# A change to a kernel

A Trainium2 kernel in raw Bass. Each change is traced through the code before it is run; then its result is given, and at the end why.

## The inputs

From the reference program:

~~~python
D_MODEL = 1024
BATCH = 1
SEQ = 256
DEPTH = 2
FOURIER_WIDTH = D_MODEL // 2
FOURIER_GROUPS = 4
CONV_WIDTH = D_MODEL // 2
CONV_KERNEL = 31
HEAD_DIM = 64
N_Q_HEADS = D_MODEL // HEAD_DIM
N_KV_HEADS = N_Q_HEADS // 4
WINDOW = 128
BLOCK = 128
ROPE_THETA = 10000.0
N_EXPERTS = 16
EXPERT_FF = D_MODEL
CAPACITY_FACTOR = 2
EPS = 1e-6
N_EVEN = (DEPTH + 1) // 2
N_ODD = DEPTH // 2
F32 = jnp.float32
D_FF = 2816
Q_BLOCK = 128
N_BRANCH = 3
SB_HEADS = 8
SB_HD = 64
MLA_HEADS = 8
MLA_NOPE = 64
MLA_ROPE = 32
MLA_V = 64
MLA_Q_LORA = 256
MLA_KV_LORA = 128
NSA_HEADS = 8
NSA_GROUPS = 2
NSA_REP = NSA_HEADS // NSA_GROUPS
NSA_HD = 64
CMP_LEN = 32
CMP_STRIDE = 16
CMP_HIDDEN = 128
SLC_LEN = 64
SLC_TOPK = 16
SLC_Q_CHUNK = 64
WIN = 512
FORCE_SCORE = 1e3
NEG_INF = -1e30
SB_W = SB_HEADS * SB_HD
NSA_KV_W = NSA_GROUPS * NSA_HD
N_IN = sum(IN_SIZES)
_drawn_inputs = setup_inputs
def setup_inputs(seed=0):
    out = dict(first_inputs(seed))
    for name, value in second_inputs(seed + 1).items():
        if name != "x":
            out[name + "_2"] = value
    return out
def setup_inputs(seed=0):
    import zlib
    import numpy as np
    out = dict(_drawn_inputs(seed))
    spreads = {}
    factors = {'mix_norm_g': 7.908,
     'ffn_norm_g': 4.654,
     'conv_b': 5.565,
     'conv_ln_g': 8.0,
     'conv_ln_b': 8.0,
     'attn_sink': 8.0,
     'router_b': 8.0,
     'mla_q_norm_2': 8.0,
     'mla_kv_norm_2': 5.108,
     'mla_qk_gain_q_2': 8.0,
     'mla_qk_gain_k_2': 8.0,
     'nsa_q_gain_2': 8.0,
     'nsa_k_gain_2': 8.0}
    for name, (base, spread) in spreads.items():
        noise = np.random.default_rng([zlib.crc32(name.encode()), seed]).standard_normal(out[name].shape)
        drawn = base * np.exp(spread * noise) if base else spread * noise
        out[name] = __import__('jax').numpy.asarray(drawn.astype(out[name].dtype))
    for name, factor in factors.items():
        out[name] = (out[name] * factor).astype(out[name].dtype)
    return out
~~~

## The kernel

This version passes the check below. Parts that the changes do not touch are left out, as marked.

~~~python
import itertools
import math
import numpy as np
import concourse.bass as bass
from concourse import mybir
from concourse.alu_op_type import AluOpType as ALU
F32 = mybir.dt.float32
I32 = mybir.dt.int32
F32R = mybir.dt.float32r
ACT = mybir.ActivationFunctionType
AX = mybir.AxisListType
P = 128
S = 256
TT = S // P
D = 1024
KT = D // P
EPS = 1e-6
NEG = -1e30
# ... lines 19 to 26 left out
CONV_N = S + CONV_K // 2 + 1
SPARE = CONV_N // 2 + 1 - P
HD = 64
# ... lines 30 to 32 left out
SLOT = 2048
N_SLOT = 13
LENT = 6
# ... lines 36 to 42 stand in the diff
    def __init__(self, nc, name, keys):
        self.name, self.sem, self.n = name, nc.alloc_semaphore("s_" + name), 0
        self.place = {key if type(key) is tuple else (key,): i + 1 for i, key in enumerate(keys)}
    def at(self, *key):
        key = key[0] if len(key) == 1 and type(key[0]) is tuple else key
        return self.sem, self.place[key]
    def inc(self, *key):
        key = key[0] if len(key) == 1 and type(key[0]) is tuple else key
        self.n += 1
        assert self.place[key] == self.n, (self.name, key, self.place[key], self.n)
        return self.sem, 1
class Line:
    def __init__(self, nc, name):
        self.sem, self.n, self.now = nc.alloc_semaphore("s_own_" + name), 0, None
    def own(self):
        self.n += 1
        self.now = (self.sem, self.n)
        return self.sem, 1
    def ev(self, event, *key):
        step = event.inc(*key)
        self.now = event.at(*key)
        return step
def keys(*dims):
    return list(itertools.product(*[range(d) if type(d) is int else d for d in dims]))
def run(steps):
    for _ in steps:
# ... lines 69 to 72 left out
        for st in list(streams):
# ... lines 74 to 102 left out
    causal = np.where(i[None, :] <= i[:, None], 0.0, NEG)
# ... lines 104 to 113 left out
    cos, sin = _rope(np.arange(S), 32)
    c["cos64"], c["sin64"] = _tiles(cos), _tiles(sin)
    cos, sin = _rope(np.arange(S), 16)
    c["cos32"], c["sin32"] = _tiles(cos), _tiles(sin)
    ends = np.arange(16) * 16 + 31
    cos, sin = _rope(ends, 32)
# ... lines 120 to 137 left out
    out, at = {}, 0
# ... lines 139 to 175 left out
    scale = np.where(np.arange(P + SPARE) % (CONV_N // 2) == 0, 1.0, 2.0) / CONV_N
# ... lines 177 to 191 left out
def build(nc, A, consts, n_col, n_row):
    T, V, C, G, Y = nc.tensor, nc.vector, nc.scalar, nc.gpsimd, nc.sync
# ... lines 194 to 196 left out
    ring_sb = sb("ring", N_SLOT, SLOT)
    x = sb("x", TT, D)
    xn_at = -(-nc.sbuf_base // 32) * 32
    xn = sb("xn", TT, D)
# ... lines 201 to 209 left out
    off, at = {}, 0
# ... lines 211 to 214 left out
    col_off, _ = _offsets(COLS)
    row_off, _ = _offsets(ROWS)
# ... lines 217 to 222 left out
    psum = nc.alloc_psum_tensor("psum", [P, 8, 512], F32)
# ... lines 224 to 230 left out
    def K(name):
        a, n = off[name]
        return const_sb[:, a:a + n]
# ... lines 234 to 236 left out
    def row(name, a=0, n=None):
        o, full = row_off[name]
        return row_sb[:, o + a:o + a + (n or full - a)]
# ... lines 240 to 245 left out
        def __init__(self, plain, rounded, size, at=0):
            self.plain, self.rounded, self.size, self.top = plain, rounded, size, at
        def take(self, *shape, rounded=False):
            a, n = self.top, int(np.prod(shape))
            self.top += n
            assert self.top <= self.size, self.top
            return shaped((self.rounded if rounded else self.plain)[:, a:a + n], shape)
# ... lines 253 to 261 left out
    def wide(ap, n):
        return ap.unsqueeze(1).broadcast_to([ap.shape[0], n, ap.shape[1]])
    def deep(ap, n):
        return ap.unsqueeze(2).broadcast_to([ap.shape[0], ap.shape[1], n])
    def even_odd(v):
        return v.rearrange("p (a b) -> p b a", b=2)
# ... lines 268 to 271 left out
    def halves(v):
        return v.rearrange("p (b a) -> p b a", b=2)
# ... lines 274 to 290 left out
    sp_off, _ = _offsets(SPECTRUM)
# ... lines 292 to 294 left out
    at_.ang, at_.r, at_.cos, at_.sin = r.take(TT, 32), r.take(TT, 32), r.take(TT, 32), r.take(TT, 32)
    at_.kdup, at_.v = r.take(TT, 4, 2, HD), r.take(TT, 4 * HD)
    at_.qT, at_.kT, at_.oT = r.take(8, S), r.take(4, S), r.take(8, S)
# ... lines 298 to 305 left out
    at_.t1, at_.t2 = r.take(8, 32), r.take(8, 32)
# ... lines 307 to 328 left out
    ff.silu, ff.hid, ff.sums = a.take(S), a.take(2, S), a.take(2, S)
    for call in range(1, 4):
        cut_bufs[("ff", call)] = cut_bufs[("ff", 0)]
    mx = Space()
    a = arena_from(0)
    cut_bufs[("mi", 0)] = cut_bufs[("mi", 1)] = [(a.take(SLOT, rounded=True), a.take(SLOT, rounded=True)) for _ in range(2)]
    mx.hT_high, mx.hT_low = a.take(KT, S, rounded=True), a.take(KT, S, rounded=True)
    a, r = arena_from(0), lent_from(0)
# ... lines 337 to 346 stand in the diff
    mx.gates = r.take(TT, 24)
    mark_sb = r.top
    mx.sqT, mx.skT, mx.sv = r.take(4, S), r.take(4, S), r.take(TT, 512)
    mx.z, mx.sp = r.take(2, 3 * P), r.take(2, 3 * P)
    mx.cT, mx.qm, mx.km = a.take(3, S), a.take(TT, 768), a.take(TT, 8, 96)
    mx.mt1, mx.mt2 = a.take(TT, 8, 16), a.take(TT, 8, 16)
    mx.kv5 = mx.kv.rearrange("p t (a b c) -> p t a b c", a=2, b=2)
    r = lent_from(mark_sb)
    mx.bufs = [(r.take(4, S), r.take(2, 4, P), r.take(32)) for _ in range(2)]
    a = arena_from(mark_prep)
    mx.qT, mx.kT = a.take(4, S), a.take(4, S)
    mark_nsa = a.top
    e = Room(early_f, None, EARLY)
    mx.TB, mx.hsb, mx.hTs = e.take(32, 2, 16), e.take(P), e.take(2, 32)
    mx.kc, mx.vc, mx.kcT = e.take(HD), e.take(HD), e.take(32)
    mx.ct1, mx.ct2, mx.rr = e.take(32), e.take(32), e.take(HD)
    mx.qn, mx.kd = a.take(TT, 512), a.take(TT, 4, 2, HD)
    mx.nt1, mx.nt2 = a.take(8, 32), a.take(8, 32)
    a = arena_from(mark_nsa)
    mx.E, mx.pT = a.take(8, 32), a.take(8, P)
    a, r = arena_from(mark_o), lent_from(3 * TT * D)
    mx.y, mx.prod = a.take(TT, D), a.take(2, 512)
    a = arena_from(mark_mla)
    cut_bufs[("mo", 0)] = cut_bufs[("mo", 1)] = [(a.take(SLOT, rounded=True), a.take(SLOT, rounded=True)) for _ in range(2)]
    mx.oT_high, mx.oT_low = r.take(3, 4, S, rounded=True), r.take(3, 4, S, rounded=True)
    r = lent_from(3 * TT * D)
    mx.yT_high, mx.yT_low = r.take(KT, S, rounded=True), r.take(KT, S, rounded=True)
    class E:
        pass
    E.inputs, E.cols_in = nc.alloc_semaphore("s_inputs"), nc.alloc_semaphore("s_cols_in")
    E.ident_in, E.x_in = nc.alloc_semaphore("s_ident_in"), nc.alloc_semaphore("s_x_in")
    E.cond_a = Event(nc, "cond_silu", keys(1))
    E.cond_v = Event(nc, "cond", ["zero", 0])
    E.mod_slice = Event(nc, "mod_products", keys(4, 12))
    E.mod_part = Event(nc, "mod_parts", keys(4))
    E.gate_part = Event(nc, "gate_parts", keys(4))
    E.mod_cols = Event(nc, "mod_columns", [(m, c) for m in range(4) for c in range(2 if m == 2 else 1)])
    E.mod_biased = Event(nc, "mod_biased", [(m, c) for m in range(4) for c in range(2 if m == 2 else 1)])
    E.mod_gate = Event(nc, "mod_gate", [(m, n) for m in (0, 1, 3) for n in range(2)])
    E.gate_out = Event(nc, "gate_rows", [(m, n) for m in (0, 1, 2, 3) for n in range(2)])
    E.spread_v, E.spread_p = Event(nc, "spread_wide", keys(1)), Event(nc, "spread_products", keys(1))
    split_shift, split_gain, routed = (0, 2), (5, 6, 7, 8, 9, 10), (1, 3)
    E.x_new = Event(nc, "x_new", keys(11, (0, "half", 1)))
    E.norm_act = Event(nc, "norm_act", keys(11, ("sqrt0", "x0", "sqrt1", "x1")))
    E.norm_r0 = Event(nc, "norm_r0", keys(11))
    E.norm_dve = Event(nc, "norm_dve", keys(11, ("tail", "r1", "x1")))
    E.hT_pe = Event(nc, "hT_turned", [(u, k) for u in range(11) if u != 4 for k in range(KT)])
    E.hT_act = Event(nc, "hT_act", [(u, k) for u in range(4) for k in range(KT) if k % 2])
    E.hT_high = Event(nc, "hT_high", [(u, k) for u in range(11) if u in split_shift + split_gain for k in range(KT)])
    E.hT_dve = Event(nc, "hT_dve", [(u, k) for u in range(11) if u != 4 for k in range(KT) if u not in routed or k % 2 == 0])
    E.gained = Event(nc, "gained", keys(4))
    E.hT_whole = Event(nc, "hT_whole", [(u, k) for u in (6, 9) for k in (0, 4, 5, 6, 1, 2, 3, 7)])
    E.hT_sum = Event(nc, "hT_sum", [(u, k) for u in split_shift for k in range(0, KT, 2)])
# ... lines 400 to 402 left out
    E.cut_high, E.cut_low = Event(nc, "cut_high", pieces), Event(nc, "cut_low", pieces)
    final = {(st, c, n - 1) for st, c, n in stages if st != "mi"} | {("mo", c, p) for c in range(2) for p in (1, 3, 5)}
    products = {"fc": 6, "at": 6, "ff": FT, "mi": 9, "mo": 0}
    E.cut_used = Event(nc, "cut_multiplied", [(st, c, p) for st, c, n in stages for p in range(products[st], n)
                                              if (st, c, p) not in final])
    E.rows = Event(nc, "rows_product", [(st, c, p, b) for st, c, n in stages for p in range(n) if (st, c, p) in final
                                        for b in range(4)])
    E.fc_pe = Event(nc, "fc_pe", ["gate0", "gate1", "value0", "value1", "taps", ("f", 0), ("f", 1), "ahead", ("f", 2), ("f", 3), *[("back", j) for j in range(4)],
                                    "mean"] + [("ch", g) for g in range(4)] + ["var"] + [("seq", g) for g in range(4)])
    E.fc_act = Event(nc, "fc_act", [("sig", n) for n in range(TT)] + ["w", "wx"] + [("uf", n) for n in range(4)] +
                     [("conv", n) for n in range(4)] + [("mid", g) for g in range(4)] + [("std", 0)] + [("yf", g) for g in range(4)] +
                     [(s, n) for n in range(4) for s in ("silu", "yc")])
    E.fc_dve = Event(nc, "fc_dve", [("glu", n) for n in range(TT)] + ["gw"] +
                     [("cen", 0), ("sq", 0), ("var", 0)] + [("norm", n) for n in range(4)] + [("yf", g) for g in range(4)] +
                     [("yc", n) for n in range(4)])
# ... lines 418 to 463 left out
                                  [("z", 0)] + [(s, m) for n in range(4) for s, m in (("suffix", n), ("z", n + 1), ("pv", n)) if m < 4]])
    E.sb_w = Event(nc, "sb_w", keys(2, 4))
# ... lines 466 to 481 stand in the diff
    E.cs_dve = Event(nc, "cmp_probs", keys(2, TT, ("sub", "p", "pT", "o")))
    E.o_high, E.o_low = Event(nc, "o_high", keys(2, 3)), Event(nc, "o_low", keys(2, 3))
# ... lines 484 to 526 left out
    LOW_W, GATE_W = 416, 24
# ... lines 528 to 665 left out
    def tensor_program():
# ... lines 667 to 1158 left out
        def mla_prepare(l):
            yield
            T.wait_ge(*E.ml_dve.at(l, "low"))
            for k in range(3):
                for t in range(TT):
                    i = tp(psum[:, 4 + k, t * P:(t + 1) * P], mx.low[:, t, k * P:(k + 1) * P])
                i.then_inc(*E.ml_pe.inc(l, ("c", k)))
            T.wait_ge(*E.ml_dve.at(l, ("c", 2)))
            slot, *landed = got["uq", l]
            T.wait_ge(*landed)
            for t in range(TT):
# ... lines 1170 to 1176 stand in the diff
                    i.then_inc(*E.ml_pe.inc(l, ("q", turn)))
            yield
            slot, *landed = got["ukv", l]
            T.wait_ge(*landed)
# ... lines 1181 to 1187 stand in the diff
            left = {5: E.ml_act.at(l, ("v", 1)), 6: E.ml_act.at(l, ("v", 2)), 7: E.ml_act.at(l, ("v", 3))}
# ... lines 1189 to 1199 stand in the diff
                    T.wait_ge(*left[turn - 3])
                    for t in range(TT):
                        i = tp(psum[0:96, 4 + turn % 3, t * P:(t + 1) * P], v4[:, t, h, :])
                    i.then_inc(*E.ml_pe.inc(l, (dst, h)))
                    left[turn] = E.ml_act.at(l, (dst, h)) if h % 2 else E.ml_dve.at(l, (dst, h))
# ... lines 1205 to 1207 left out
        def compress(l):
            yield
            for c in range(2):
# ... lines 1211 to 1221 left out
                mm(psum[:, 7, c * 32:(c + 1) * 32], mx.hsb, K("stack"), True, True).then_inc(*E.cm_pe.inc(l, ("turn", c)))
# ... lines 1223 to 1226 left out
            for c in range(2):
                at = 1536 + c * HD
                i = mm(psum[0:32, 7, (1 + c) * HD:(2 + c) * HD], mx.hTs[:, c, :], slot[:, at:at + HD], True, True)
# ... lines 1230 to 1240 stand in the diff
                if k >= 3:
                    T.wait_ge(*(E.ns_act.at(l, ("T", k - 3)) if (k - 3) % 2 else E.ns_dve.at(l, ("T", k - 3))))
                for t in range(TT):
                    src = mx.qn[:, t, k * P:(k + 1) * P] if k < 4 else mx.kd[:, t, k - 4].rearrange("p a d -> p (a d)")
                    i = tp(psum[:, 4 + k % 3, t * P:(t + 1) * P], src)
                i.then_inc(*E.ns_pe.inc(l, k))
            T.wait_ge(*E.ns_act.at(l, ("T", 5)))
# ... lines 1248 to 1277 left out
        def mixer(l):
# ... lines 1279 to 1315 left out
            filled = [0]
            def fillers():
                for n in range(8):
                    slots = [got["fill", l, n, s] for s in range(2)]
                    for t in range(TT):
                        if n + t:
                            T.wait_ge(*(E.filled.at(l, n, 0) if t else E.filled.at(l, n - 1, 1)))
                        for s, (slot, *landed) in enumerate(slots):
                            if t == 0:
                                T.wait_ge(*landed)
                            for k in range(4):
                                i = mm(psum[:, 7, :], hT[:, s * 4 + k, t * P:(t + 1) * P], slot[:, k * 512:(k + 1) * 512],
                                       s + k == 0, s * 4 + k == KT - 1)
                                if k == 3:
                                    i.then_inc(*E.fill.inc(l, n, t, s))
                                if k % 2 and s + k < 4:
                                    yield
# ... lines 1333 to 1346 stand in the diff
            weave(fill, STEPS_B[0], (attention(mla_units, 8 + 12 * l, [(0, 1)], [2], 3, mx.bufs), STEPS_B[1]), (nsa_all(), STEPS_B[2]))
            T.wait_ge(*E.o_out.at(8 + 12 * l + 3))
            T.wait_ge(*E.cs_dve.at(l, 1, "o"))
            weave(fill, STEPS_C, (attention(nsa_units, 12 + 12 * l, bufs=mx.bufs), 1))
            run(fill)
# ... lines 1352 to 1385 left out
    at_units = [dict(
        heads=range(4 * hg, 4 * hg + 4), t=t, keys=2, mask=K("mask_lo" if t == 0 else "mask_hi"), scale=HD ** -0.5,
        sink=row("attn_sink", 4 * hg, 4),
        q=lambda h: at_.qT[64 * (h % 2):64 * (h % 2) + 64, h // 2, :],
        k=lambda h: at_.kT[64 * (h % 2):64 * (h % 2) + 64, h // 4, :],
        v=lambda h, kt: at_.v[:, kt, (h // 4) * HD:(h // 4 + 1) * HD],
        out=at_.oT[:, 2 * hg:2 * hg + 2, t * P:(t + 1) * P],
# ... lines 1393 to 1399 stand in the diff
        heads=range(4 * hg, 4 * hg + 4), t=t, keys=t + 1, mask=causal[t], scale=HD ** -0.5, add=True,
        gate=mx.gates[:, t, 8 + 8 * br + 4 * hg:12 + 8 * br + 4 * hg],
        q=lambda h: mx.qT[64 * (h % 2):64 * (h % 2) + 64, h // 2, :],
        k=lambda h, br=br: mx.kT[64 * (h % 2):64 * (h % 2) + 64, 2 * br + h // 4, :],
        v=lambda h, kt, br=br: mx.kv5[:, kt, br, 1, (h // 4) * HD:(h // 4 + 1) * HD],
        out=mx.oT[:, 2, 2 * hg:2 * hg + 2, t * P:(t + 1) * P]) for hg in range(2) for br in range(2) for t in range(TT)]
    def scalar_program():
        def af(out, a, f, **kw):
            return C.activation(out, a, f, **kw)
# ... lines 1409 to 1556 left out
        def experts(layer, ahead):
# ... lines 1558 to 1575 left out
            for n in (1, 3):
                C.wait_ge(*E.rt_pe.at(layer, ("first", n)))
                for j, k in enumerate((n, n + 4)):
                    i = af(m.xg[:, 0, k, :], psum[:, 2 + n, j * P:(j + 1) * P], ACT.Identity, scale=gain_col[:, k:k + 1],
                           bias=mods[1][:, k:k + 1])
# ... lines 1581 to 1583 left out
            for g in range(N_GRP):
# ... lines 1585 to 1590 left out
                if g == 0:
                    for k in range(1, KT, 2):
                        C.wait_ge(*E.rt_pe.at(layer, ("gather", k)))
                        af(m.xg[:, 1:N_GRP, k, :], psum[:, 4 + k % 4, 0:3 * P].rearrange("p (g c) -> p g c", g=3), ACT.Identity,
                           scale=gain_col[:, k:k + 1], bias=mods[1][:, k:k + 1]).then_inc(*act.ev(E.rt_act, layer, ("xg", k)))
                if layer + g == 0:
# ... lines 1597 to 1602 left out
                    af(at_.cos, at_.r, ACT.Sin).then_inc(*act.ev(E.at_act, "cos"))
                    C.preload_act_table(ACT.Silu)
        def attention(units, base, score_banks=((0, 1), (2, 3)), turn_banks=(4, 5), out_bank=6, bufs=None, late=None, after=None):
            def front(u, n):
                probs, _, st = bufs[n % 2]
                w = u["keys"] * P
# ... lines 1609 to 1616 stand in the diff
                if n >= 2:
                    C.wait_ge(*E.pv.at(base + n - 2))
                for kt in range(u["keys"]):
                    C.wait_ge(*E.turned.at(base + n, kt))
                    src = psum[:, turn_banks[kt % len(turn_banks)], :].rearrange("p (j c) -> p j c", j=4)
                    af(PT[:, kt, :, :], src, ACT.Copy).then_inc(*act.ev(E.probs_T, base + n, kt))
# ... lines 1623 to 1636 left out
        def windowed():
            high, low = mix_parts
# ... lines 1639 to 1646 left out
            def turned(i, b):
                k = at_turns[i]
                C.wait_ge(*E.at_turn.at(i))
                dst = at_.qT[:, k, :] if k < 8 else at_.kT[:, k - 8, :]
                af(dst, psum[:, b, 0:S], ACT.Copy).then_inc(*act.ev(E.at_odd, i // 2))
# ... lines 1652 to 1693 left out
        def stick_breaking(l):
            for n in range(4):
# ... lines 1696 to 1703 left out
                af(mx.z, mx.z, ACT.Exp).then_inc(*act.ev(E.sb_w, l, n))
                if n < 3:
# ... lines 1706 to 1730 stand in the diff
                        C.wait_ge(*E.ml_pe.at(l, (key, h)))
                        af(dst[0:96, h, :], psum[0:96, 4 + turn % 3, 0:S], ACT.Copy).then_inc(*act.ev(E.ml_act, l, (key, h)))
# ... lines 1733 to 1735 left out
        def compress(l):
# ... lines 1737 to 1744 left out
            gelu(0)
            summed(1)
# ... lines 1747 to 1761 stand in the diff
                dst = mx.qT[:, k, :] if k < 4 else mx.kT[:, k - 4, :]
                af(dst, psum[:, 4 + k % 3, 0:S], ACT.Copy).then_inc(*act.ev(E.ns_act, l, ("T", k)))
            yield
        def compressed(l):
            for t in range(TT):
                C.wait_ge(*E.cs_dve.at(l, t, "sub"))
                af(mx.E, mx.E, ACT.Exp).then_inc(*act.ev(E.cs_act, l, t))
# ... lines 1769 to 1771 left out
        def mixer(l):
# ... lines 1773 to 1776 left out
            for n in range(10):
# ... lines 1778 to 1781 left out
                dst, sc = (mx.sqT[:, n, :], HD ** -0.5) if n < 4 else (mx.skT[:, n - 4, :], 1.0) if n < 8 else (mx.cvT, 1.0)
# ... lines 1783 to 1786 left out
            for i2 in range(2):
# ... lines 1788 to 1793 left out
                dst, width = ((mx.sv, 512), (mx.low, LOW_W))[i2]
# ... lines 1795 to 1797 left out
            filled = [0]
            def fillers():
                for n in range(8):
                    for t in range(TT):
# ... lines 1802 to 1804 left out
                        C.wait_ge(*E.fill.at(l, n, t, 1))
                        dst = (mx.nq, mx.kv)[n][:, t, :] if n < 2 else mx.merge[:, (n - 2) // 2, t, n % 2 * 512:(n % 2 + 1) * 512]
                        af(dst, psum[:, 7, :], ACT.Copy).then_inc(*act.ev(E.filled, l, n, t))
# ... lines 1808 to 1821 stand in the diff
            def after(n):
                if n in (4, 5):
# ... lines 1824 to 1861 left out
    def vector_program():
        def tt(out, a, b, op):
            return V.tensor_tensor(out, a, b, op)
        def ts(out, a, s1, s2=None, op0=ALU.mult, op1=None):
            if op1 is None:
                return V.tensor_scalar(out, a, s1, None, op0)
            return V.tensor_scalar(out, a, s1, s2, op0, op1)
        def stt(out, a, s, b, op0, op1):
            return V.scalar_tensor_tensor(out, a, s, b, op0, op1)
        def cp(out, a):
            return V.tensor_copy(out, a)
        def red(out, a, op):
            return V.tensor_reduce(out, a, AX.X, op)
        def alone(instruction):
            instruction.then_inc(*dve.own())
            V.wait_ge(*dve.now)
# ... lines 1878 to 2149 left out
        def attention(units, base, score_banks=((0, 1), (2, 3)), turn_banks=(4, 5), out_bank=6, bufs=None, late=None, after=None):
            def front(u, n):
                probs, _, st = bufs[n % 2]
# ... lines 2153 to 2157 left out
                for j in range(4):
                    i = V.tensor_tensor_reduce(out=probs[:, j, 0:w], in0=psum[:, banks[j // 2], (j % 2) * S:(j % 2) * S + w],
                                               in1=u["mask"], scale=u["scale"], scalar=NEG, op0=ALU.add, op1=ALU.max,
                                               accum_out=st[:, j:j + 1])
                i.then_inc(*dve.ev(E.masked, base + n))
                V.wait_ge(*dve.now)
                if u.get("sink") is not None:
# ... lines 2165 to 2171 stand in the diff
                (tt(u["out"], u["out"], src, ALU.add) if u.get("add") else cp(u["out"], src)).then_inc(*dve.ev(E.o_out, base + n))
            def back(u, n):
                probs, _, st = bufs[n % 2]
                w = u["keys"] * P
                V.wait_ge(*E.expd.at(base + n))
# ... lines 2177 to 2199 left out
        def rope(dst1, dst2, s1, s2, cos, sin, t1, t2):
            tt(t1, s1, cos, ALU.mult)
            alone(tt(t2, s2, sin, ALU.mult))
            alone(tt(dst1, t1, t2, ALU.subtract))
            tt(t1, s2, cos, ALU.mult)
            alone(tt(t2, s1, sin, ALU.mult))
            return tt(dst2, t1, t2, ALU.add)
# ... lines 2207 to 2244 left out
            def turned(i, b):
                k = at_turns[i]
                V.wait_ge(*E.at_turn.at(i))
                dst = at_.qT[:, k, :] if k < 8 else at_.kT[:, k - 8, :]
                cp(dst, psum[:, b, 0:S]).then_inc(*dve.ev(E.at_even, i // 2))
# ... lines 2250 to 2274 left out
        def swiglu(call, norm, layer):
# ... lines 2276 to 2286 left out
            for f in range(FT):
# ... lines 2288 to 2290 left out
                src = psum[:, 4 + 2 * (f % 2):6 + 2 * (f % 2), :].rearrange("p b (a s) -> p b s a", a=2)
# ... lines 2292 to 2299 left out
                tt(ff.hid[:, f % 2, :], ff.sums[:, 1, :], ff.silu, ALU.mult).then_inc(*dve.ev(E.hid, call, f))
            hid_low(FT - 1)
# ... lines 2302 to 2322 stand in the diff
                V.wait_ge(*E.sb_z.at(l, n))
                tt(mx.sp, mx.sp, wide(K("strict"), 2), ALU.mult).then_inc(*dve.ev(E.sb_sp, l, n))
# ... lines 2325 to 2328 left out
                tt(mx.z, psum[:, 2:4, 0:3 * P], wide(K("strict_add"), 2), ALU.add).then_inc(*dve.ev(E.sb_add, l, n))
# ... lines 2330 to 2332 left out
        def mla_prepare(l):
            tmp = xn[:, :, 0:768]
            sums = mx.mla_sums
# ... lines 2336 to 2342 left out
            i.then_inc(*dve.ev(E.ml_dve, l, "var"))
            squeezed_var(l)
            V.wait_ge(*E.ml_act.at(l, "sqrt"))
            alone(V.reciprocal(sums[:, :, 0:2], sums[:, :, 0:2]))
# ... lines 2347 to 2391 stand in the diff
                    V.wait_ge(*E.mi_act.at(l, ("f", 9)))
                    V.wait_ge(*E.cm_pe.at(l, ("h1", 0)))
                else:
                    V.wait_ge(*dve.now)
# ... lines 2396 to 2415 left out
        def squeezed_key(l):
            kc, rr = mx.kc[0:32, :], mx.rr[0:32, :]
            V.wait_ge(*E.cm_act.at(l, "sqrt"))
            alone(V.reciprocal(stat[0:32, 0:1], stat[0:32, 0:1]))
            alone(ts(kc, kc, stat[0:32, 0:1]))
            alone(tt(kc, kc, row("nsa_k_gain_2", l * HD, HD)[0:32], ALU.mult))
            alone(rope(rr[:, 0:32], rr[:, 32:64], kc[:, 0:32], kc[:, 32:64], K("cos_cmp")[0:32], K("sin_cmp")[0:32],
                       mx.ct1[0:32], mx.ct2[0:32]))
# ... lines 2424 to 2453 stand in the diff
                cp(dst, psum[:, 4 + k % 3, 0:S]).then_inc(*dve.ev(E.ns_dve, l, ("T", k)))
            V.wait_ge(*E.cm_pe.at(l, "kcT"))
            cp(mx.kcT, psum[:, 6, 0:32]).then_inc(*dve.ev(E.cm_dve, l, "kcT"))
            yield
        def compressed(l):
            E4 = mx.E.rearrange("p (b a) n -> p b a n", b=2)
            ok = K("cmp_ok").rearrange("p (t g n) -> p t g n", t=TT, g=2)
            add = K("cmp_add").rearrange("p (t g n) -> p t g n", t=TT, g=2)
# ... lines 2462 to 2600 left out
def declare(nc, arrays):
    A = {}
    for n, a in arrays.items():
        A[n] = nc.dram_tensor("in_" + n, a.shape, mybir.dt.from_np(a.dtype), kind="ExternalInput").ap()
    A["out"] = nc.dram_tensor("out_dram", (1, S, D), F32, kind="ExternalOutput").ap()
    return A
def kernel(**inputs):
# ... lines 2608 to 2611 left out
    A = declare(nc, arrays)
# ... lines 2613 to 2615 left out
~~~

## The check

Each version is built for the chip and then run in the instruction-level simulator with its race detector on. The run must end, and the outputs must be finite and agree with the reference within bounds. A version can fail by a data race, a semaphore race, a deadlock, NaN or inf, wrong values, a read of memory that it has not written, or a refusal by the build. The simulator fills memory that was never written with NaN and refuses most reads of bytes that still belong to an earlier tile. The race detector takes semaphore waits and drains, with what follows from them, as order. Queue order serves between TensorE's matmuls and transposes, except in the row-tile case below; on another engine it does not order a compute instruction's write after an earlier compute instruction's read, whatever the distance. It also counts as data races, when nothing orders them, two engines on one PSUM bank and 32-partition quadrant, reads included; two matmuls from different row tiles of one tiling mode into one bank and quadrant; and two Pool instructions in which different Q7 cores both read or both write the same 16 partitions, the cores being counted from each operand's start partition. A wait on an engine's compute instruction covers its earlier compute instructions. Most reads of SBUF or PSUM bytes last written under another tensor's name are refused, padding included.

## Change 1, to the kernel above

~~~diff
--- before.py
+++ after.py
@@ -36,7 +36,7 @@
 NORM_STEPS = (2, 3, 6)
 ROUTER_STEPS = ((5, 2), (2, 0))
 ROPE_STEPS, LATE_STEPS = 2, 4
-STEPS_A = (1, 1, 3)
+STEPS_A = (1, 1, 2)
 STEPS_B = (1, 1, 2)
 STEPS_C = 1
 class Event:
@@ -337,10 +337,12 @@
     mx.oT = a.take(3, 4, S)
     mark_o = a.top
     mx.nq, mx.kv = a.take(TT, 512), a.take(TT, 512)
-    mx.mla_sums, mx.nsa_sums = a.take(TT, 8), a.take(TT, 8)
+    mx.mla_sums, mx.mla_r, mx.nsa_sums = a.take(TT, 8), a.take(TT, 8), a.take(TT * 12)
+    mx.kr_sums, mx.kr = a.take(TT), a.take(TT, 32)
     mx.vm = a.take(TT, 8, HD)
     mark_mla = a.top
     mx.mqT, mx.mkT = a.take(8, S), a.take(8, S)
+    mx.k_squares = mx.mkT[:, 0:4, :].rearrange("p a s -> p (a s)").rearrange("p (t h d) -> p t h d", t=TT, h=8)
     mark_prep = a.top
     mx.merge, mx.low = r.take(3, TT, D), r.take(TT, 416)
     mx.ckT, mx.cvT = r.take(S), r.take(S)
@@ -466,16 +468,16 @@
     E.sb_sp, E.sb_add = Event(nc, "sb_softplus", keys(2, 4)), Event(nc, "sb_add", keys(2, 4))
     E.ml_pe = Event(nc, "mla_pe", keys(2, [("c", k) for k in range(3)] + [("q", n) for n in range(4)] +
                                        [("kv", n) for n in range(4)] + [("qT", h) for h in range(8)] + [("kT", h) for h in range(8)]))
-    E.ml_act = Event(nc, "mla_act", keys(2, ["sqrt"] + [("v", n) for n in range(4)] + ["q_sqrt"] +
-                                         [("qT", h) for h in range(1, 8, 2)] + ["k_sqrt"] + [("kT", h) for h in range(1, 8, 2)]))
+    E.ml_act = Event(nc, "mla_act", keys(2, ["kr_squares", "sqrt"] + [("q_squares", n) for n in range(4)] + [("v", n) for n in range(4)] +
+                                         ["qk_sqrt"] + [("qT", h) for h in range(1, 8, 2)] + [("kT", h) for h in range(1, 8, 2)]))
     E.ml_dve = Event(nc, "mla_dve", keys(2, ["var", "low", ("c", 0), ("c", 1), ("c", 2)] + [("q", n) for n in range(4)] +
-                                         [("k", n) for n in range(4)] + ["q_var", "q"] + [("qT", h) for h in range(0, 8, 2)] +
-                                         ["k_var", "k"] + [("kT", h) for h in range(0, 8, 2)]))
+                                         [("k", n) for n in range(4)] + ["q", "k_var"] + [("qT", h) for h in range(0, 8, 2)] +
+                                         ["k"] + [("kT", h) for h in range(0, 8, 2)]))
     E.cm_pe = Event(nc, "cmp_pe", keys(2, [(s, c) for c in range(2) for s in ("h0", "h1", "turn")] + ["out", "kcT"]))
     E.cm_act = Event(nc, "cmp_act", keys(2, [(s, c) for c in range(2) for s in ("hsb", "gelu")] + ["sqrt"]))
     E.cm_dve = Event(nc, "cmp_dve", keys(2, [("TB", 0), ("TB", 1), "out", "var", "dup", "kcT"]))
-    E.ns_act = Event(nc, "nsa_act", keys(2, [("sqrt", n) for n in range(3)] + [("T", k) for k in (1, 3, 5, 7)]))
-    E.ns_dve = Event(nc, "nsa_dve", keys(2, [("var", n) for n in range(3)] + ["roped"] + [("T", k) for k in (0, 2, 4, 6)]))
+    E.ns_act = Event(nc, "nsa_act", keys(2, ["squares", "sqrt"] + [("T", k) for k in (1, 3, 5, 7)]))
+    E.ns_dve = Event(nc, "nsa_dve", keys(2, ["var", "roped"] + [("T", k) for k in (0, 2, 4, 6)]))
     E.ns_pe = Event(nc, "nsa_pe", keys(2, KT))
     E.cs_pe = Event(nc, "cmp_scores", keys(2, TT, ("s", "turn", "o")))
     E.cs_act = Event(nc, "cmp_exp", keys(2, TT))
@@ -1170,7 +1172,7 @@
                 for n in range(2):
                     turn = 2 * t + n
                     if turn >= 3:
-                        T.wait_ge(*E.ml_dve.at(l, ("q", turn - 3)))
+                        T.wait_ge(*E.ml_act.at(l, ("q_squares", turn - 3)))
                     for k in range(2):
                         at = k * 768 + n * 384
                         i = mm(psum[:, 4 + turn % 3, 0:384], mx.cT[:, k, t * P:(t + 1) * P], slot[:, at:at + 384], k == 0, k == 1)
@@ -1181,7 +1183,7 @@
             for t in range(TT):
                 for n in range(2):
                     turn = 4 + 2 * t + n
-                    T.wait_ge(*(E.ml_dve.at(l, ("q", turn - 3)) if turn < 7 else E.ml_act.at(l, ("v", turn - 7))))
+                    T.wait_ge(*E.ml_act.at(l, ("q_squares", turn - 3) if turn < 7 else ("v", turn - 7)))
                     mm(psum[:, 4 + turn % 3, :], mx.cT[:, 2, t * P:(t + 1) * P], slot[:, n * 512:(n + 1) * 512],
                        True, True).then_inc(*E.ml_pe.inc(l, ("kv", turn - 4)))
             yield
@@ -1189,11 +1191,6 @@
             turn = 8
             for v, dst, ready in ((mx.qm, "qT", "q"), (mx.km.rearrange("p t h d -> p t (h d)"), "kT", "k")):
                 yield
-                yield
-                for t in range(TT):
-                    yield
-                for t in range(TT):
-                    yield
                 T.wait_ge(*E.ml_dve.at(l, ready))
                 v4 = v.rearrange("p t (h d) -> p t h d", d=96)
                 for h in range(8):
@@ -1230,11 +1227,7 @@
             i.then_inc(*E.cm_pe.inc(l, "out"))
             yield
         def nsa_prepare(l):
-            for _ in range(3):
-                for _ in range(4):
-                    yield
-            for _ in range(TT):
-                yield
+            for _ in range(7):
                 yield
             T.wait_ge(*E.ns_dve.at(l, "roped"))
             for k in range(KT):
@@ -1333,14 +1326,14 @@
                         filled[0] += 1
                         yield
             def nsa_all():
-                while filled[0] < 2 * TT:
-                    next(fill)
                 yield from nsa_prepare(l)
                 yield from compressed(l)
             fill = fillers()
             mla = mla_prepare(l)
             next(mla)
             weave(fill, STEPS_A[0], (stick_breaking(l), STEPS_A[1]), (mla, STEPS_A[2]))
+            while filled[0] < 2 * TT:
+                next(fill)
             T.wait_ge(*E.sb_o.at(l, 3))
             T.wait_ge(*E.ml_act.at(l, ("kT", 7)))
             T.wait_ge(*E.ml_dve.at(l, ("kT", 6)))
@@ -1393,7 +1386,7 @@
         turned=(E.at_even.at(5), E.at_odd.at(5)) if hg == 2 and t == 0 else ()) for hg in range(4) for t in range(TT)]
     causal = [K("mask_lo")[:, P:S], K("mask_lo")]
     mla_units = [dict(
-        heads=range(4 * hg, 4 * hg + 4), t=t, keys=t + 1, mask=causal[t], scale=96 ** -0.5,
+        heads=range(4 * hg, 4 * hg + 4), t=t, keys=t + 1, mask=causal[t], scale=96 ** -0.5, r=mx.mla_r[:, t, 4 * hg:4 * hg + 4],
         q=lambda h: mx.mqT[0:96, h, :], k=lambda h: mx.mkT[0:96, h, :], v=lambda h, kt: mx.vm[:, kt, h, :],
         out=mx.oT[:, 1, 2 * hg:2 * hg + 2, t * P:(t + 1) * P]) for hg in range(2) for t in range(TT)]
     nsa_units = [dict(
@@ -1609,8 +1602,11 @@
                 C.wait_ge(*E.neg_max.at(base + n))
                 if u.get("sink") is not None:
                     af(st[:, 12:16], st[:, 12:16], ACT.Exp)
+                r = u.get("r")
                 for j in range(4):
-                    i = af(probs[:, j, 0:w], probs[:, j, 0:w], ACT.Exp, bias=st[:, 4 + j:5 + j], accum_out=st[:, 8 + j:9 + j])
+                    h = j % 2 * 2 + j // 2
+                    i = af(probs[:, j, 0:w], probs[:, j, 0:w], ACT.Exp, bias=st[:, 4 + j:5 + j],
+                           scale=1.0 if r is None else r[:, h:h + 1], accum_out=st[:, 8 + j:9 + j])
                 i.then_inc(*act.ev(E.expd, base + n))
             def back(u, n):
                 PT = bufs[n % 2][1]
@@ -1706,25 +1702,36 @@
                     C.preload_act_table(ACT.Softplus)
                 yield
         def mla_prepare(l):
+            C.wait_ge(*E.mi_act.at(l, ("t", 1)))
+            for t in range(TT):
+                i = af(xn[:, t, 768:800], mx.low[:, t, 384:416], ACT.Square, accum_out=mx.kr_sums[:, t:t + 1])
+            i.then_inc(*act.ev(E.ml_act, l, "kr_squares"))
+            C.preload_act_table(ACT.Sqrt)
             C.wait_ge(*E.ml_dve.at(l, "var"))
             af(mx.mla_sums[:, :, 0:2], mx.mla_sums[:, :, 0:2], ACT.Sqrt).then_inc(*act.ev(E.ml_act, l, "sqrt"))
             C.wait_ge(*E.cm_dve.at(l, "var"))
             af(stat[0:32, 0:1], stat[0:32, 0:1], ACT.Sqrt).then_inc(*act.ev(E.cm_act, l, "sqrt"))
             yield
+            for n in range(4):
+                C.wait_ge(*E.ml_dve.at(l, ("q", n)))
+                af(xn[:, n // 2, n % 2 * 384:(n % 2 + 1) * 384], psum[:, 4 + n % 3, 0:384], ACT.Square).then_inc(
+                    *act.ev(E.ml_act, l, ("q_squares", n)))
             yield
             for n in range(4):
                 turn = 4 + n
                 C.wait_ge(*E.ml_dve.at(l, ("k", n)))
                 src = psum[:, 4 + turn % 3, :].rearrange("p (h d) -> p h d", d=P)
-                af(mx.vm[:, n // 2, 4 * (n % 2):4 * (n % 2) + 4, :], src[:, :, HD:P], ACT.Copy).then_inc(*act.ev(E.ml_act, l, ("v", n)))
+                heads = slice(4 * (n % 2), 4 * (n % 2) + 4)
+                af(mx.vm[:, n // 2, heads, :], src[:, :, HD:P], ACT.Copy)
+                af(mx.k_squares[:, n // 2, heads, :], src[:, :, 0:HD], ACT.Square).then_inc(*act.ev(E.ml_act, l, ("v", n)))
             yield
+            yield
+            C.wait_ge(*E.ml_dve.at(l, "k_var"))
+            af(mx.mla_r, mx.mla_r, ACT.Sqrt)
+            af(mx.mla_sums, mx.mla_sums, ACT.Sqrt).then_inc(*act.ev(E.ml_act, l, "qk_sqrt"))
             turn = 8
-            for name, dst, key in (("q", mx.mqT, "qT"), ("k", mx.mkT, "kT")):
-                yield
-                C.wait_ge(*E.ml_dve.at(l, name + "_var"))
-                af(mx.mla_sums, mx.mla_sums, ACT.Sqrt).then_inc(*act.ev(E.ml_act, l, name + "_sqrt"))
-                yield
-                for _ in range(2 * TT):
+            for n, (dst, key) in enumerate(((mx.mqT, "qT"), (mx.mkT, "kT"))):
+                if n:
                     yield
                 for h in range(8):
                     if h % 2:
@@ -1747,15 +1754,14 @@
             gelu(1)
             yield
         def nsa_prepare(l):
-            for n, heads in ((0, 8), (1, 2), (2, 2)):
-                yield
-                C.wait_ge(*E.ns_dve.at(l, ("var", n)))
-                sums = mx.nsa_sums[:, :, 0:heads]
-                af(sums, sums, ACT.Sqrt).then_inc(*act.ev(E.ns_act, l, ("sqrt", n)))
-                yield
-                for _ in range(TT):
-                    yield
-            for _ in range(2 * TT):
+            C.wait_ge(*E.filled.at(l, 1, 1))
+            af(xn[:, :, 0:512], mx.nq, ACT.Square)
+            af(xn[:, :, 512:768].rearrange("p t (a c) -> p t a c", a=2), mx.kv5[:, :, :, 0, :], ACT.Square).then_inc(
+                *act.ev(E.ns_act, l, "squares"))
+            yield
+            C.wait_ge(*E.ns_dve.at(l, "var"))
+            af(mx.nsa_sums, mx.nsa_sums, ACT.Sqrt).then_inc(*act.ev(E.ns_act, l, "sqrt"))
+            for _ in range(6):
                 yield
             for k in range(1, KT, 2):
                 C.wait_ge(*E.ns_pe.at(l, k))
@@ -1808,14 +1814,14 @@
                         filled[0] += 1
                         yield
             def nsa_all():
-                while filled[0] < 2 * TT:
-                    next(fill)
                 yield from nsa_prepare(l)
                 yield from compressed(l)
             fill = fillers()
             mla = mla_prepare(l)
             next(mla)
             weave(fill, STEPS_A[0], (stick_breaking(l), STEPS_A[1]), (mla, STEPS_A[2]))
+            while filled[0] < 2 * TT:
+                next(fill)
             weave(fill, STEPS_B[0], (attention(mla_units, 8 + 12 * l, [(0, 1)], [2], 3, mx.bufs), STEPS_B[1]), (nsa_all(), STEPS_B[2]))
             def o_high(br):
                 af(mx.oT_high[:, br], mx.oT[:, br], ACT.Copy).then_inc(*act.ev(E.o_high, l, br))
@@ -2165,7 +2171,11 @@
                     sink = even_odd(u["sink"])
                     alone(tt(halves(st[:, 0:4]), halves(st[:, 0:4]), sink, ALU.max))
                     tt(halves(st[:, 12:16]), sink, halves(st[:, 0:4]), ALU.subtract)
-                ts(st[:, 4:8], st[:, 0:4], -1.0).then_inc(*dve.ev(E.neg_max, base + n))
+                if u.get("r") is None:
+                    i = ts(st[:, 4:8], st[:, 0:4], -1.0)
+                else:
+                    i = stt(halves(st[:, 4:8]), halves(st[:, 0:4]), -1.0, even_odd(u["r"]), ALU.mult, ALU.mult)
+                i.then_inc(*dve.ev(E.neg_max, base + n))
             def finish(u, n):
                 src = psum[:, out_bank, 0:2 * P].rearrange("p (a c) -> p a c", a=2)
                 V.wait_ge(*E.pv.at(base + n))
@@ -2302,21 +2312,13 @@
             for _ in range(FT // 2 - 1):
                 next(pieces)
             add_rows("ff", call, 32, u, lambda xs, rows: stt(xs, rows, 0.5, xs, ALU.mult, ALU.add))
-        def head_norm(v, heads, width, g, sums, tmp, var, sqrt):
-            v4 = v.rearrange("p t (h d) -> p t h d", d=width)
-            t4 = tmp.rearrange("p t (h d) -> p t h d", d=width)
-            V.wait_ge(*dve.now)
-            alone(tt(tmp, v, v, ALU.mult))
-            yield
-            alone(red(sums, t4, ALU.add))
-            ts(sums, sums, 1.0 / width, EPS, ALU.mult, ALU.add).then_inc(*dve.ev(*var))
-            V.wait_ge(*sqrt)
-            alone(V.reciprocal(sums, sums))
-            yield
-            for t in range(TT):
-                alone(tt(v4[:, t], v4[:, t], deep(sums[:, t, :], width), ALU.mult))
-                alone(tt(v4[:, t], v4[:, t], wide(g, heads), ALU.mult))
-                yield
+        def rope_in_place(s1, s2, cos, sin, t1, t2, t3, t4):
+            tt(t1, s1, cos, ALU.mult)
+            tt(t2, s2, sin, ALU.mult)
+            tt(t3, s2, cos, ALU.mult)
+            alone(tt(t4, s1, sin, ALU.mult))
+            tt(s1, t1, t2, ALU.subtract)
+            return tt(s2, t3, t4, ALU.add)
         def stick_breaking(l):
             for n in range(4):
                 yield
@@ -2347,45 +2349,65 @@
             for j, (a, n_) in enumerate(two):
                 i = tt(mx.low[:, :, a:a + n_], mx.low[:, :, a:a + n_], deep(sums[:, :, j], n_), ALU.mult)
             i.then_inc(*dve.ev(E.ml_dve, l, "low"))
+            cosm, sinm = (K(n).rearrange("p (t d) -> p t d", t=TT) for n in ("cos32", "sin32"))
+            g = row("mla_qk_gain_k_2", l * 96 + HD, 32)
+            alone(tt(mx.kr, mx.low[:, :, 384:416], wide(g, TT), ALU.mult))
+            alone(rope_in_place(mx.kr[:, :, 0:16], mx.kr[:, :, 16:32], cosm, sinm, *(mx.mt1[:, :, n] for n in range(4))))
+            V.wait_ge(*E.ml_act.at(l, "kr_squares"))
             yield
             for k in range(3):
                 V.wait_ge(*E.ml_pe.at(l, ("c", k)))
                 g = col("mla_q_norm_2", l * 2 + k, 1) if k < 2 else col("mla_kv_norm_2", l, 1)
                 ts(mx.cT[:, k, :], psum[:, 4 + k, 0:S], g).then_inc(*dve.ev(E.ml_dve, l, ("c", k)))
+            g = row("mla_qk_gain_q_2", l * 96, 96)
             for n in range(4):
                 V.wait_ge(*E.ml_pe.at(l, ("q", n)))
-                cp(mx.qm[:, n // 2, n % 2 * 384:(n % 2 + 1) * 384], psum[:, 4 + n % 3, 0:384]).then_inc(*dve.ev(E.ml_dve, l, ("q", n)))
+                dst, src = mx.qm[:, n // 2, n % 2 * 384:(n % 2 + 1) * 384], psum[:, 4 + n % 3, 0:384]
+                tt(dst.rearrange("p (h d) -> p h d", d=96), src.rearrange("p (h d) -> p h d", d=96), wide(g, 4), ALU.mult).then_inc(
+                    *dve.ev(E.ml_dve, l, ("q", n)))
             yield
+            g = row("mla_qk_gain_k_2", l * 96, 96)
             for n in range(4):
                 V.wait_ge(*E.ml_pe.at(l, ("kv", n)))
                 src = psum[:, 4 + (4 + n) % 3, :].rearrange("p (h d) -> p h d", d=P)
-                cp(mx.km[:, n // 2, 4 * (n % 2):4 * (n % 2) + 4, 0:HD], src[:, :, 0:HD]).then_inc(*dve.ev(E.ml_dve, l, ("k", n)))
-            for t in range(TT):
-                i = cp(mx.km[:, t, :, HD:96], wide(mx.low[:, t, 384:416], 8))
-            alone(i)
+                tt(mx.km[:, n // 2, 4 * (n % 2):4 * (n % 2) + 4, 0:HD], src[:, :, 0:HD], wide(g[:, 0:HD], 4), ALU.mult).then_inc(
+                    *dve.ev(E.ml_dve, l, ("k", n)))
             yield
             cosm, sinm = (K(n).rearrange("p (t d) -> p t d", t=TT) for n in ("cos32", "sin32"))
-            turn = 8
-            for v, gname, dst, name, key in ((mx.qm, "mla_qk_gain_q_2", mx.mqT, "q", "qT"),
-                                             (mx.km.rearrange("p t h d -> p t (h d)"), "mla_qk_gain_k_2", mx.mkT, "k", "kT")):
-                yield from head_norm(v, 8, 96, row(gname, l * 96, 96), sums, tmp, (E.ml_dve, l, name + "_var"),
-                                     E.ml_act.at(l, name + "_sqrt"))
-                v4 = v.rearrange("p t (h d) -> p t h d", d=96)
-                for t in range(TT):
-                    u4 = tmp[:, t, 0:256].rearrange("p (h d) -> p h d", h=8)
-                    alone(rope(u4[:, :, 0:16], u4[:, :, 16:32], v4[:, t, :, 64:80], v4[:, t, :, 80:96], wide(cosm[:, t, :], 8),
-                               wide(sinm[:, t, :], 8), mx.mt1[:, t], mx.mt2[:, t]))
-                    i = cp(v4[:, t, :, 64:96], u4)
-                    if t:
-                        i.then_inc(*dve.ev(E.ml_dve, l, name))
+            def over_heads(table):
+                return table.unsqueeze(2).broadcast_to([P, TT, 8, 16])
+            V.wait_ge(*E.ml_act.at(l, ("q_squares", 3)))
+            alone(red(mx.mla_r, tmp.rearrange("p t (h d) -> p t h d", d=96), ALU.add))
+            ts(mx.mla_r, mx.mla_r, 1.0 / 96, EPS, ALU.mult, ALU.add)
+            q4 = mx.qm.rearrange("p t (h d) -> p t h d", d=96)
+            spare = xn[:, :, 768:D].rearrange("p t (a h d) -> p t a h d", a=2, h=8)
+            rope_in_place(q4[:, :, :, 64:80], q4[:, :, :, 80:96], over_heads(cosm), over_heads(sinm), mx.mt1, mx.mt2,
+                          spare[:, :, 0], spare[:, :, 1]).then_inc(*dve.ev(E.ml_dve, l, "q"))
+            yield
+            V.wait_ge(*E.ml_act.at(l, ("v", 3)))
+            alone(red(sums, mx.k_squares, ALU.add))
+            alone(tt(sums, sums, deep(mx.kr_sums, 8), ALU.add))
+            ts(sums, sums, 1.0 / 96, EPS, ALU.mult, ALU.add).then_inc(*dve.ev(E.ml_dve, l, "k_var"))
+            def turned(dst, key, first, h):
+                if h % 2 == 0:
+                    V.wait_ge(*E.ml_pe.at(l, (key, h)))
+                    cp(dst[0:96, h, :], psum[0:96, 4 + (first + h) % 3, 0:S]).then_inc(*dve.ev(E.ml_dve, l, (key, h)))
+            for h in range(8):
+                turned(mx.mqT, "qT", 8, h)
+                if h % 3 == 2:
                     yield
-                for h in range(8):
-                    if h % 2 == 0:
-                        V.wait_ge(*E.ml_pe.at(l, (key, h)))
-                        cp(dst[0:96, h, :], psum[0:96, 4 + turn % 3, 0:S]).then_inc(*dve.ev(E.ml_dve, l, (key, h)))
-                    turn += 1
-                    if h % 3 == 2:
-                        yield
+            V.wait_ge(*E.ml_act.at(l, "qk_sqrt"))
+            V.reciprocal(mx.mla_r, mx.mla_r)
+            alone(V.reciprocal(sums, sums))
+            for t in range(TT):
+                tt(mx.km[:, t, :, 0:HD], mx.km[:, t, :, 0:HD], deep(sums[:, t, :], HD), ALU.mult)
+                i = tt(mx.km[:, t, :, HD:96], wide(mx.kr[:, t, :], 8), deep(sums[:, t, :], 32), ALU.mult)
+            i.then_inc(*dve.ev(E.ml_dve, l, "k"))
+            yield
+            for h in range(8):
+                turned(mx.mkT, "kT", 16, h)
+                if h % 3 == 2:
+                    yield
         def compress(l):
             for c, (src, pe_name) in enumerate(((mx.ckT, "cmp_pos_k_2"), (mx.cvT, "cmp_pos_v_2"))):
                 if c:
@@ -2424,30 +2446,51 @@
             dup = mx.hsb[0:32, :].rearrange("p (a d) -> p a d", a=2)
             cp(dup, wide(rr, 2)).then_inc(*dve.ev(E.cm_dve, l, "dup"))
         def nsa_prepare(l):
-            tmp = xn[:, :, 0:512]
             V.wait_ge(*E.filled.at(l, 1, 1))
             cos, sin = (K(n).rearrange("p (t d) -> p t d", t=TT) for n in ("cos64", "sin64"))
-            yield from head_norm(mx.nq, 8, HD, row("nsa_q_gain_2", l * HD, HD), mx.nsa_sums, tmp, (E.ns_dve, l, ("var", 0)),
-                                 E.ns_act.at(l, ("sqrt", 0)))
+            q_sums, k_sums = (mx.nsa_sums[:, a:b].rearrange("p (t h) -> p t h", t=TT) for a, b in ((0, 16), (16, 24)))
+            V.wait_ge(*E.ns_act.at(l, "squares"))
+            red(q_sums, xn[:, :, 0:512].rearrange("p t (h d) -> p t h d", d=HD), ALU.add)
+            alone(red(k_sums, xn[:, :, 512:768].rearrange("p t (h d) -> p t h d", d=HD), ALU.add))
+            ts(mx.nsa_sums, mx.nsa_sums, 1.0 / HD, EPS, ALU.mult, ALU.add).then_inc(*dve.ev(E.ns_dve, l, "var"))
             squeezed_key(l)
-            for br in range(2):
-                yield from head_norm(mx.kv5[:, :, br, 0, :], 2, HD, row("nsa_k_gain_2", l * HD, HD), mx.nsa_sums[:, :, 0:2],
-                                     tmp[:, :, 0:P], (E.ns_dve, l, ("var", 1 + br)), E.ns_act.at(l, ("sqrt", 1 + br)))
+            V.wait_ge(*E.ns_act.at(l, "sqrt"))
+            alone(V.reciprocal(mx.nsa_sums, mx.nsa_sums))
+            yield
+            g = row("nsa_q_gain_2", l * HD, HD)
+            for t in range(TT):
+                v4 = mx.nq[:, t, :].rearrange("p (h d) -> p h d", d=HD)
+                alone(tt(v4, v4, deep(q_sums[:, t, :], HD), ALU.mult))
+                alone(tt(v4, v4, wide(g, 8), ALU.mult))
+                yield
+            g = row("nsa_k_gain_2", l * HD, HD)
+            def keys_of(t):
+                return mx.kv5[:, t, :, 0, :].rearrange("p b (h d) -> p b h d", d=HD)
+            def over(a, n):
+                return a.unsqueeze(1).unsqueeze(1).broadcast_to([P, 2, 2, n])
+            for t in range(TT):
+                r4 = k_sums[:, t, :].rearrange("p (b h) -> p b h", b=2).unsqueeze(3).broadcast_to([P, 2, 2, HD])
+                i = tt(keys_of(t), keys_of(t), r4, ALU.mult)
+            alone(i)
+            for t in range(TT):
+                i = tt(keys_of(t), keys_of(t), over(g, HD), ALU.mult)
+            alone(i)
+            yield
             for t in range(TT):
                 v4 = mx.nq[:, t, :].rearrange("p (h d) -> p h d", d=HD)
                 o4 = mx.qn[:, t, :].rearrange("p (h d) -> p h d", d=HD)
                 alone(rope(o4[:, :, 0:32], o4[:, :, 32:64], v4[:, :, 0:32], v4[:, :, 32:64], wide(cos[:, t, :], 8),
                            wide(sin[:, t, :], 8), mx.nt1, mx.nt2))
                 yield
-                for br in range(2):
-                    k4 = mx.kv5[:, t, br, 0, :].rearrange("p (h d) -> p h d", d=HD)
-                    o4 = mx.kd[:, t, 2 * br:2 * br + 2, 0, :]
-                    alone(rope(o4[:, :, 0:32], o4[:, :, 32:64], k4[:, :, 0:32], k4[:, :, 32:64], wide(cos[:, t, :], 2),
-                               wide(sin[:, t, :], 2), mx.nt1[:, 0:2], mx.nt2[:, 0:2]))
+            t1, t2 = (v[:, 0:4].rearrange("p (b h) d -> p b h d", b=2) for v in (mx.nt1, mx.nt2))
+            for t in range(TT):
+                k4 = keys_of(t)
+                o4 = mx.kd[:, t, :, 0, :].rearrange("p (b h) d -> p b h d", b=2)
+                alone(rope(o4[..., 0:32], o4[..., 32:64], k4[..., 0:32], k4[..., 32:64], over(cos[:, t, :], 32),
+                           over(sin[:, t, :], 32), t1, t2))
                 i = cp(mx.kd[:, t, :, 1, :], mx.kd[:, t, :, 0, :])
-                if t:
-                    i.then_inc(*dve.ev(E.ns_dve, l, "roped"))
-                yield
+            i.then_inc(*dve.ev(E.ns_dve, l, "roped"))
+            yield
             for k in range(0, KT, 2):
                 V.wait_ge(*E.ns_pe.at(l, k))
                 dst = mx.qT[:, k, :] if k < 4 else mx.kT[:, k - 4, :]
~~~

### Trace

1. Hunks in order.
 - `STEPS_A` mla step 3→2.
 - Arena: `mla_r`, `kr_sums`, `kr` added, `nsa_sums` resized to 24, `k_squares` a view of `mkT[:, 0:4]`.
 - Keys of `ml_act`, `ml_dve`, `ns_act`, `ns_dve`.
 - PE: q and kv bank-release waits move to `q_squares`; yields removed in `mla_prepare` and `nsa_prepare`; forced fills move out of `nsa_all`.
 - `mla_units` gets `r`; ACT exp gets a scale pointer.
 - ACT `mla_prepare` and `nsa_prepare` do the squares.
 - DVE: `neg_max` by stt, `head_norm` gone, `rope_in_place` new, `mla_prepare` and `nsa_prepare` rewritten.

2. Do the event orders match issue order, since `inc` asserts it?
 - ACT `mla_prepare` issues kr_squares, sqrt, q_squares 0..3, v 0..3, qk_sqrt, odd qT, odd kT: the key list.
 - DVE issues var, low, c 0..2, q 0..3, k 0..3, "q", "k_var", even qT, "k", even kT: the key list.
 - ns_act is squares, sqrt, T 1,3,5,7; ns_dve is var, roped, T 0,2,4,6. All agree.

3. Do mla segments line up across engines? Segments are split at yields.
 - DVE: 0 var/low/kr; 1 c and q; 2 k parts; 3 "q"; 4 k_var and qT 0-2; 5 qT 3-5; 6 qT 6-7 and "k"; 7-9 kT.
 - ACT: 0 kr_squares, sqrt; 1 q_squares; 2 v; 3 empty; 4 qk_sqrt then qT; its `if n: yield` opens 7.
 - PE: 1 c and q; 2 kv; 3 empty; 4 waits "q"; 7 waits "k". PE's and ACT's yields inside the head loops lie in left-out lines; DVE's printed `h % 3 == 2` is the matching pattern.
 - Every wait points to the same or an earlier segment, and within segment 4 k_var precedes both qk_sqrt and the qT copies. "k" (DVE 6) needs qk_sqrt (ACT 4). No cycle. With a step of 2, round 1 still covers segments 1 and 2, so uq and ukv are used in the same round as before.

4. PSUM banks 4 to 6.
 - q turns 0..3 take 4,5,6,4. Turn 3 waits q_squares 0; turns 4,5,6 wait q_squares 1,2,3 on banks 5,6,4; turn 7 waits v 0 on bank 5.
 - DVE reads bank q n first; ACT does `C.wait_ge(*E.ml_dve.at(l, ("q", n)))` before reading it. The k/v pair does the same, and `("v", n)` sits on the second ACT read. PE therefore follows both readers. The Trainium skill's PSUM page raises a collision for two readers too; none overlaps here.

5. MLA arithmetic.
 - Old: normalise, gain, rope. New q: gain from PSUM, rope, with the row factor left to exp; squares come from the raw PSUM. The factor is positive and constant per head and row, so max and rope commute with it.
 - k: nope squares plus `kr_sums`, over 96. kr gets gain columns 64:96, is roped once, then multiplied by `sums` with the nope part.
 - `rope_in_place`: s1·cos − s2·sin and s2·cos + s1·sin, as in `rope`; all four products complete at `alone` before s1 is overwritten.

6. Is the head order in the exp scale right? `h = j % 2 * 2 + j // 2` gives 0,2,1,3. `even_odd(r)` on four columns gives [0,2],[1,3] against `halves` [0,1],[2,3]: the same map, and the one the sink uses. Bias is −max·r, scale r; a mask of −1e30 times r stays finite in fp32. A [P,1] scale pointer is legal by the Trainium skill's ScalarE page.

7. `mla_r` lifetime. red, then `alone`, then ts; ACT takes sqrt after k_var, which is later on DVE. `V.reciprocal(mla_r)` has no increment, but the following `alone(V.reciprocal(sums, sums))` covers it. ACT reads it after neg_max. Ordered.

8. xn scratch.
 - ACT writes 768:800 after `mi_act ("t", 1)`, which follows the mi products and hence PE's transposes of xn.
 - `spare` (768:1024 = 2·8·16) is written by DVE after its kr_squares wait.
 - q_squares fill 0:768, each after DVE's q n, past the var squares. DVE reads after q_squares 3.
 - In nsa, ACT overwrites 0:768; it has already waited k_var, later than DVE's red of `tmp`. DVE reads after "squares". All bytes read are written first, under xn.
 - Other phase-B users of xn columns 512:768 would be in left-out lines; none is printed.

9. `k_squares`: 4·256 = 1024 = 2·8·64. Written by ACT with v n, read by DVE after v 3 and finished by `alone` before k_var. kT copies need PE "kT", which needs "k". By the printed takes it starts near float 8314, over `hT_high` of the mi stage; that reader ended before `("t", 1)`. `kr` and the sums lie over mi cut buffers, likewise finished.

10. DVE same-engine hazards. The skill's VectorE page warns that DRAIN does not make read-after-write safe.
 - qm: written at q n, reread after q_squares 3, for which ACT waited on q 3. Covered.
 - km: reread after v 3. kr: `alone` twice. mt1: the kr rope is inside `alone` before the q rope rewrites it.
 - `red(q_sums)` lacks a wait, but `alone(red(k_sums))` covers it.
 - The two key loops wait on their last `i`, which covers t = 0. kd copies are covered by roped.

11. nsa shapes. q_sums columns 0:16 are (2,8), k_sums 16:24 are (2,4), in branch-then-group order as `kv5[:, :, :, 0, :]` squares. `over` gives [P,2,2,n] against `keys_of(t)` [P,2,2,64]. At most three free dimensions per operand. PSUM appears as one input only.

12. Could nsa deadlock, with DVE segment 0 waiting on "sqrt" while ACT issues sqrt in segment 1?
 - DVE: squares wait, var, `squeezed_key`, sqrt wait, all before its first yield. ACT: squares, yield, var wait, sqrt.
 - `STEPS_B[2]` is 2, so ACT's segments 0 and 1 belong to one round. A fill step between them would need only PE's fill, which needs only earlier ACT events. No return edge to DVE's later work appears. The weave body is left out.
 - Afterwards: PE 7 yields, DVE 7, ACT 1+6; transposes are in segment 7 everywhere.

13. Forced fills now run after phase A on PE and ACT alike. PE's fill waits only on `filled`, ACT's only on `fill`; both run to n < 2 before phase B, so `filled (1,1)` is issued before the ACT squares wait on it. Bank 7 alone is used.

14. Space: growth is 16+8+2+64 = 90 floats, 360 bytes per partition. The arena total is in left-out lines, so no sum can be formed.

15. Forecast: no fault is found. The riskiest new access is ACT's squares read beside DVE's read of the same bank, closed by `C.wait_ge(*E.ml_dve.at(l, ("q", n)))` and PE's wait on q_squares. The remaining doubt is the weave alignment of step 12 and the unseen arena limit. A pass is expected.

Verdict before the run: it passes the check (chance of passing: 83 in 100).

### Result

The version passed the check. It also gave the right result on a Trainium2 chip.

## Why change 1 passed

A near version failed with a data race:

~~~text
RaceCondition: Single-core race (core 0)
READ(ring) without proper synchronization with prior op WRITE(ring) which is Activation instruction #359, but this READ is only synchronized with Activation instructions through #357.
Prior Instruction I-13070 : ACT Activation wait:S[s_mi_pe]>=14 out=[dt.float32@ring_set+20896:[[26624, 128], [1, 416]]] in=[dt.float32@psum_set+1536:[[4096, 128], [1, 416]], 0, 1, 0] func=ActivationFunctionType.Copy  update:S[s_mi_act]++1
[cut]
~~~

From that version to this one:

~~~diff
--- before.py
+++ after.py
@@ -1703,4 +1703,5 @@
                 yield
         def mla_prepare(l):
+            C.wait_ge(*E.mi_act.at(l, ("t", 1)))
             for t in range(TT):
                 i = af(xn[:, t, 768:800], mx.low[:, t, 384:416], ACT.Square, accum_out=mx.kr_sums[:, t:t + 1])
~~~

The most fragile access is the first one in ACT's `mla_prepare`. `af(xn[:, t, 768:800], mx.low[:, t, 384:416], ACT.Square, ...)` reads what ACT itself copied into `mx.low` shortly before, in the mixer loop that has `dst, width = ((mx.sv, 512), (mx.low, LOW_W))[i2]`. Producer and consumer share one queue, and the checker takes semaphore waits, not ACT queue order, as order. `C.wait_ge(*E.mi_act.at(l, ("t", 1)))` is a wait on ACT's own event, so the copy has completed before the squares read it.

The near version differs only by lacking that line. Its message names a prior ACT Copy from `psum_set+1536`, 416 wide, the value of `LOW_W`. It signals `s_mi_act`, the semaphore of the added wait. The READ on `ring` was synchronized through ACT #357, while the write is #359. The reader's id is cut, so the t=1 square is likely, not certain.

The deciding rule comes from the message. The VectorE page of the Trainium skill reports stale same-engine reads on trn2 for VectorE and for a ScalarE accumulator reused as `scale`. The near version on a chip: not run.

The other ACT self-reads that the change adds, `mx.nq` and `mx.kv5`, stand behind `C.wait_ge(*E.filled.at(l, 1, 1))`.

The trace in hindsight. The forecast was right. Step 8 came nearest: it cites `mi_act ("t", 1)`, but only as cover for overwriting the `xn` scratch. It does not mention that the same instruction reads `mx.low`, which ACT had just written. Step 10 looked for same-engine hazards on DVE alone, so the deciding read-after-write on ACT was not tested, and step 15 named a PSUM bank instead.

Step 13 is false in one clause: PE's fill does not wait only on `filled`, since `fillers` also has `T.wait_ge(*landed)` at t = 0. Step 12's clause that PE's fill "needs only earlier ACT events" omits the same wait. Neither slip changes the forecast. Recounted and holding: banks 4, 5, 6, 4; float 8314 for `k_squares`; 90 floats or 360 bytes of growth; seven nsa yields per engine.

Steps 3, 8, 12 and 14 leaned on left-out lines (head-loop yields, other `xn` users, the weave body, the arena total). The pass settles the alignment and space doubts for this version.

To carry over. When a change adds a ScalarE instruction that reads a buffer which ScalarE itself filled earlier, look for a wait that covers that producer's completion, or an explicit drain, before the read. Check each operand such a wait covers, not only the scratch output.
